# A change to a kernel

A Trainium2 kernel in Tile for eight cores. Each change is traced through the code before it is run; then its result is given, and at the end why.

## The inputs

From the reference program:

~~~python
D_MODEL = 1024
BATCH = 1
SEQ = 256
DEPTH = 1
MEM_LEN = 256
MEM_HEADS = 4
MEM_HEAD_DIM = D_MODEL // MEM_HEADS
A_HEADS = 8
A_HEAD_DIM = 64
A_WIDTH = A_HEADS * A_HEAD_DIM
MOBA_BLOCK = 256
MOBA_TOPK = 3
B_HEADS = 4
B_QK_DIM = 64
B_V_DIM = 2 * B_QK_DIM
B_QK_WIDTH = B_HEADS * 2 * B_QK_DIM
B_WIDTH = B_HEADS * B_V_DIM
MIX_WIDTH = A_WIDTH + B_WIDTH
IN_WIDTH = 3 * A_WIDTH + 2 * B_QK_WIDTH + B_WIDTH
IN_SPLITS = [A_WIDTH, 2 * A_WIDTH, 3 * A_WIDTH, 3 * A_WIDTH + B_QK_WIDTH, 3 * A_WIDTH + 2 * B_QK_WIDTH]
N_ATT_HEADS = A_HEADS + B_HEADS
REL_BUCKETS = 32
REL_MAX_DIST = 128
D_FF = -(-8 * D_MODEL // (3 * 256)) * 256
Q_BLOCK = 128
EPS = 1e-6
NEG_INF = -1e30
kernel_name = "hybrid_moba_diffattn_parallel_heads"
_drawn_inputs = setup_float32
def setup_float32(seed: int = 0) -> dict:
    key = jax.random.key(0)
    ks = jax.random.split(key, 24)
    f32 = jnp.float32
    def w(k, shape, fan_in):
        return jax.random.normal(k, shape, f32) * (fan_in ** -0.5)
    def gain(k, shape):
        return 1.0 + 0.02 * jax.random.normal(k, shape, f32)
    return {
        "x": jax.random.normal(ks[0], (BATCH, SEQ, D_MODEL), f32),
        "mem": jax.random.normal(ks[1], (BATCH, MEM_LEN, D_MODEL), f32),
        "mix_norm_g": gain(ks[2], (DEPTH, D_MODEL)),
        "w_in": w(ks[3], (DEPTH, D_MODEL, IN_WIDTH), D_MODEL),
        "moba_out_g": gain(ks[4], (DEPTH, A_WIDTH)),
        "diff_lambda": 0.1 * jax.random.normal(ks[5], (DEPTH, 4, B_QK_DIM), f32),
        "diff_subln_g": gain(ks[6], (DEPTH, B_V_DIM)),
        "w_out": w(ks[7], (DEPTH, MIX_WIDTH, D_MODEL), MIX_WIDTH),
        "rel_bias_table": 0.5 * jax.random.normal(ks[8], (REL_BUCKETS, N_ATT_HEADS), f32),
        "cross_norm_g": gain(ks[9], (DEPTH, D_MODEL)),
        "mem_norm_g": gain(ks[10], (DEPTH, D_MODEL)),
        "w_cq": w(ks[11], (DEPTH, D_MODEL, MEM_HEADS * MEM_HEAD_DIM), D_MODEL),
        "w_ck": w(ks[12], (DEPTH, D_MODEL, MEM_HEADS * MEM_HEAD_DIM), D_MODEL),
        "w_cv": w(ks[13], (DEPTH, D_MODEL, MEM_HEADS * MEM_HEAD_DIM), D_MODEL),
        "w_co": w(ks[14], (DEPTH, MEM_HEADS * MEM_HEAD_DIM, D_MODEL), MEM_HEADS * MEM_HEAD_DIM),
        "ffn_norm_g": gain(ks[15], (DEPTH, D_MODEL)),
        "w_gate": w(ks[16], (DEPTH, D_MODEL, D_FF), D_MODEL),
        "w_up": w(ks[17], (DEPTH, D_MODEL, D_FF), D_MODEL),
        "w_down": w(ks[18], (DEPTH, D_FF, D_MODEL), D_FF),
        "final_norm_g": gain(ks[19], (D_MODEL,)),
    }
def setup_float32(seed=0):
    import zlib
    import numpy as np
    out = dict(_drawn_inputs(seed))
    spreads = {}
    factors = {'moba_out_g': 5.146,
     'diff_subln_g': 5.799,
     'cross_norm_g': 8.0,
     'mem_norm_g': 8.0,
     'ffn_norm_g': 4.955,
     'final_norm_g': 2.853}
    for name, (base, spread) in spreads.items():
        noise = np.random.default_rng([zlib.crc32(name.encode()), seed]).standard_normal(out[name].shape)
        drawn = base * np.exp(spread * noise) if base else spread * noise
        out[name] = __import__('jax').numpy.asarray(drawn.astype(out[name].dtype))
    for name, factor in factors.items():
        out[name] = (out[name] * factor).astype(out[name].dtype)
    return out
def setup_inputs():
    return {k: jnp.asarray(v).astype(jnp.bfloat16) for k, v in setup_float32(0).items()}
~~~

## The kernel

This version passes the check below.

~~~python
import math
import ml_dtypes
import numpy as np
import concourse.bass as bass
from concourse import mybir
BF = mybir.dt.bfloat16
HF = mybir.dt.float16
F32 = mybir.dt.float32
Alu = mybir.AluOpType
Act = mybir.ActivationFunctionType
AX = mybir.AxisListType
ENG = mybir.EngineType
GROUPS = [list(range(8))]
ALL = ("core_a", "core_b", "hbm")
EPS = 1e-6
NEG = -1e30
LAMBDA_INIT = 0.8 - 0.6 * math.exp(0.0)
BUCKET_STARTS = list(range(17)) + [19, 21, 24, 27, 31, 35, 40, 46, 52, 59, 67, 77, 87, 99, 113]
FF = [(0, 128), (128, 128), (256, 96)]
def input_shard_spec():
    return {
        "w_in": (None, None, "hbm"),
        "mem": (None, None, ALL),
        "mem_norm_g": (None, ALL),
        "moba_out_g": (None, ("core_a", "core_b")),
        "w_out": (None, None, ALL),
        "w_cq": (None, None, ("core_a", "core_b")),
        "w_ck": (None, None, ("core_a", "core_b")),
        "w_cv": (None, None, ("core_a", "core_b")),
        "w_co": (None, None, ALL),
        "cross_norm_g": (None, ALL),
        "ffn_norm_g": (None, ALL),
        "w_gate": (None, None, ALL),
        "w_up": (None, None, ALL),
        "w_down": (None, ALL, None),
    }
def _bucket_onehot():
    oh = np.zeros((33, 512), np.float32)
    for j in range(512):
        d = 255 - j
        if d < 0:
            oh[32, j] = 1.0
        else:
            oh[max(b for b, s in enumerate(BUCKET_STARTS) if d >= s), j] = 1.0
    return oh.astype(ml_dtypes.bfloat16)
def _identities():
    eye = np.eye(128, dtype=np.float32)
    return np.concatenate([eye, eye[::-1]], axis=1).astype(ml_dtypes.bfloat16)
def _row_group_ones():
    key = np.arange(128) // 8
    return (key[:, None] == key[None, :]).astype(np.float32)
def kernel(tc, ins, outs):
    nc = tc.nc
    c_ident = nc.inline_tensor(_identities(), name="c_ident")
    c_onehot = nc.inline_tensor(_bucket_onehot(), name="c_onehot")
    c_rows = nc.inline_tensor(_row_group_ones(), name="c_rows")
    w_in = ins["w_in"][0].rearrange("(k p) n -> p k n", p=128)
    def kpn(name):
        return ins[name][0].rearrange("(k p) n -> p k n", p=128)
    with (
        tc.sbuf_pool(name="sb", bufs=1) as sb,
        tc.psum_pool(name="ps", bufs=1) as ps,
    ):
        def tl(shape, dt, name):
            return sb.tile(shape, dt, name=name)
        def psf(name):
            return ps.tile([128, 512], F32, name=name, tag="mm", bufs=5)
        def psm(name, dt=HF):
            return ps.tile([128, 1024], dt, name=name, tag="mm", bufs=5)
        def psr(name):
            return ps.tile([128, 512], F32, name=name, tag="tr", bufs=2)
        def psb(name, dt=HF):
            return ps.tile([128, 1024], dt, name=name, tag="tr", bufs=2)
        all1 = [tl([128, 8, 128], HF, f"all1{t}") for t in range(2)]
        sa1 = tl([128, 8, 2], F32, "sa1")
        mT = tl([128, 8, 256], HF, "mT")
        sam = tl([128, 8, 2], F32, "sam")
        all2 = tl([128, 8, 128], HF, "all2")
        sa2 = tl([128, 8, 2], F32, "sa2")
        all3 = [tl([128, 8, 128], HF, f"all3{j}") for j in range(2)]
        all4 = [tl([128, 8, 128], HF, f"all4{t}") for t in range(2)]
        sa4 = tl([128, 8, 2], F32, "sa4")
        red = [[tl([128, 8, 64], BF, f"red{t}{n}") for n in range(2)] for t in range(2)]
        fin = [tl([128, 1024], BF, "fin0")] + [tl([64, 1024], BF, f"fin1{h}") for h in range(2)]
        shared = [mT, sam, *all1, sa1, all2, sa2, *all3, *all4, sa4, *red[0], *red[1], *fin]
        with (
            tc.collective(replica_groups=GROUPS, sems=19, shared_outs=[a[:] for a in shared]) as cc,
            tc.manual_schedule(engines={ENG.PE, ENG.DVE, ENG.Activation, ENG.SP, ENG.Pool}),
            nc.allow_low_precision("row statistics travel as fp16 shares"),
        ):
            body(tc, nc, cc, sb, ps, tl, psf, psb, psm, psr, ins, outs, c_ident, c_onehot, c_rows, w_in, kpn,
                 mT, sam, all1, sa1, all2, sa2, all3, all4, sa4, red, fin)
def body(tc, nc, cc, sb, ps, tl, psf, psb, psm, psr, ins, outs, c_ident, c_onehot, c_rows, w_in, kpn,
         mT, sam, all1, sa1, all2, sa2, all3, all4, sa4, red, fin):
    sem_no = iter(range(19))
    def gather(dst, src, rearrange=None, sizes=None, repeat="R p f -> S p R f"):
        sem = cc.sems[next(sem_no)]
        if rearrange is None:
            inc = cc.remote_dma_broadcast_einops(dst, src, remote_sem=sem, repeat=repeat, **({"sizes": sizes} if sizes else {}))
        else:
            inc = cc.remote_dma_broadcast_einops(dst, src, remote_sem=sem, rearrange=rearrange, **({"sizes": sizes} if sizes else {}))
        cc.wait_inc(sem, inc, acquire=[dst])
    def after(inst, *others):
        for o in others:
            tc.add_manual_dep(inst.ins, o.ins.name,
                              mybir.DependencyInfo(mybir.DependencyClass.Sync, mybir.DependencyReason.DATA),
                              reason="keep this load behind the exchange")
    warm = tl([128, 512], BF, "warm")
    nc.vector.memset(warm[:], 0.0)
    tabt = tl([33, 12], BF, "tabt")
    nc.vector.memset(tabt[32:33, :], NEG)
    mh = tl([128, 2], F32, "mh")
    nc.vector.memset(mh[:], -0.5)
    epst = tl([128, 1], F32, "epst")
    nc.vector.memset(epst[:], EPS)
    scr = tl([128, 4], F32, "scr")
    def preload(func, i):
        nc.scalar.activation(scr[:, i:i + 1], epst[:], func)
    def spare(name):
        return ps.tile([128, 512], F32, name=name, tag="wup", bufs=1)
    wup = [spare("wup")]
    def warmup(n, cols=512):
        for i in range(n):
            nc.tensor.matmul(wup[0][:, 0:cols], warm[:, 0:128], warm[:, 0:cols], start=True, stop=True)
    xt = [tl([128, 1024], BF, f"xt{t}") for t in range(2)]
    idj = tl([128, 256], BF, "idj")
    ident, flip = idj[:, 0:128], idj[:, 128:256]
    onehot = tl([33, 512], BF, "onehot")
    grA = tl([9, 128], BF, "grA")
    mslab = tl([128, 2, 128], BF, "mslab")
    nc.sync.dma_start(out=xt[0][:], in_=ins["x"][0, 0:128, :])
    nc.scalar.dma_start(out=idj[:], in_=c_ident[:, :])
    nc.sync.dma_start(out=xt[1][:], in_=ins["x"][0, 128:256, :])
    nc.scalar.preload_act_table_set("natural_log_exp_and_others")
    nc.scalar.dma_start(out=tabt[0:32, :], in_=ins["rel_bias_table"][:, :])
    nc.scalar.dma_start(out=onehot[:], in_=c_onehot[:, :])
    nc.scalar.dma_start(out=mslab[:], in_=ins["mem"][0].rearrange("(p t) f -> p t f", t=2))
    nc.gpsimd.dma_start(out=grA[0:8, :], in_=ins["mix_norm_g"][0].rearrange("(k p) -> k p", p=128))
    nc.gpsimd.dma_start(out=grA[8:9, :], in_=ins["mem_norm_g"][:, :])
    grB = tl([4, 128], BF, "grB")
    lamb = tl([128, 256], BF, "lamb")
    nc.gpsimd.dma_start(out=grB[0:1, :], in_=ins["cross_norm_g"][:, :])
    nc.gpsimd.dma_start(out=grB[1:2, :], in_=ins["moba_out_g"][:, :])
    nc.gpsimd.dma_start(out=grB[2:3, :], in_=ins["diff_subln_g"][:, :])
    nc.gpsimd.dma_start(out=grB[3:4, :], in_=ins["ffn_norm_g"][:, :])
    nc.gpsimd.dma_start(out=lamb[:], in_=ins["diff_lambda"].rearrange("o a b -> o (a b)").broadcast_to([128, 256]))
    pid_s = nc.sync.partition_id()
    pair_s = pid_s // 2
    wq, wk, wv = (tl([128, 8, 128], BF, n) for n in ("wq", "wk", "wv"))
    nc.sync.dma_start(out=wq[:], in_=w_in[:, :, bass.ds(pair_s * 128, 128)])
    nc.sync.dma_start(out=wk[:], in_=w_in[:, :, bass.ds(pair_s * 128 + 512, 128)])
    pid_v = nc.vector.partition_id()
    half_v = pid_v % 2
    pid_p = nc.tensor.partition_id()
    ones_h = tl([128, 128], HF, "ones_h")
    nc.vector.memset(ones_h[:], 1.0)
    zer = tl([128, 8], F32, "zer")
    nc.vector.memset(zer[:], 0.0)
    ones_f = tl([128, 1], F32, "ones_f")
    nc.vector.memset(ones_f[:], 1.0)
    pay4 = [tl([128, 128], HF, f"pay4{t}") for t in range(2)]
    pay1 = [tl([128, 128], HF, f"pay1{t}") for t in range(2)]
    kinds = tl([128, 2], F32, "kinds")
    nc.vector.memset(kinds[:, 0:1], 0.0)
    nc.vector.memset(kinds[:, 1:2], 1.0)
    kind = tl([128, 1], F32, "kind")
    nc.vector.tensor_copy(kind[:], kinds[:, bass.ds(half_v, 1)])
    mhk = tl([128, 1], F32, "mhk")
    nc.vector.tensor_scalar(mhk[:], kind[:], -0.5, None, op0=Alu.mult)
    nkind = tl([128, 1], F32, "nkind")
    nc.vector.tensor_scalar(nkind[:], kind[:], -1.0, 1.0, op0=Alu.mult, op1=Alu.add)
    def power(dst, src, exponent, scale=1.0, bias=None):
        lg = tl([128, src.shape[1]], F32, "lg_" + dst.tensor.name)
        nc.scalar.activation(lg[:], src, Act.Ln, scale=scale, bias=0.0 if bias is None else bias)
        nc.scalar.activation(dst, lg[:], Act.Exp, scale=exponent)
    def mean_of_shares(out, sa, name, eps=EPS):
        n = sa.shape[1]
        j8 = tl([128, n], F32, name)
        nc.vector.scalar_tensor_tensor(j8[:], sa, eps / n, zer[:, 0:n], op0=Alu.add, op1=Alu.add, accum_out=out)
    warmup(3)
    junk = tl([128, 1024], BF, "junk")
    junkv = tl([128, 512], F32, "junkv")
    ss1 = tl([128, 2], F32, "ss1")
    r1 = tl([128, 2], F32, "r1")
    nc.scalar.activation(junk[:], xt[0][:], Act.Square, scale=1.0 / 32, accum_out=ss1[:, 0:1])
    nc.scalar.activation(junk[:], xt[1][:], Act.Square, scale=1.0 / 32, accum_out=ss1[:, 1:2])
    tabx = tl([33, 2, 4, 2], BF, "tabx")
    nc.vector.tensor_copy(tabx[:, :, :, 0], tabt[:, 0:8].rearrange("b (p m) -> b m p", m=2))
    nc.vector.tensor_copy(tabx[:, :, :, 1], tabt[:, 8:12].unsqueeze(1).broadcast_to([33, 2, 4]))
    tabs = tl([33, 2], BF, "tabs")
    nc.vector.tensor_copy(tabs[:].unsqueeze(2), tabx[:].rearrange("b m p k -> b m (p k)")[:, :, bass.ds(pid_v, 1)])
    def raw_transposes(src, tps, t, ks=range(8)):
        for k in ks:
            nc.tensor.transpose(tps[k // 4][:, (k % 4) * 256 + t * 128:(k % 4) * 256 + (t + 1) * 128],
                                src[t][:, k * 128:(k + 1) * 128], ident)
    def evac_scaled(dst, tps, g, parts):
        for eng, kk, a, b in parts:
            v_ = tps[kk][:, a * 256:b * 256].rearrange("p (k q) -> p k q", q=256)
            if eng == "v":
                nc.vector.tensor_tensor(dst[:, kk * 4 + a:kk * 4 + b, :], v_,
                                        g[:, kk * 4 + a:kk * 4 + b].unsqueeze(2).broadcast_to([128, b - a, 256]), op=Alu.mult)
            else:
                for k in range(a, b):
                    nc.scalar.activation(dst[:, kk * 4 + k, :], tps[kk][:, k * 256:(k + 1) * 256], Act.Copy,
                                         scale=g[:, kk * 4 + k:kk * 4 + k + 1])
    xT = tl([128, 8, 256], HF, "xT")
    tps = [psb(f"xtp{kk}", BF) for kk in range(2)]
    raw_transposes(xt, tps, 0)
    warmup(1)
    bps = [psf(f"bps{i}") for i in range(2)]
    for i in range(2):
        nc.tensor.matmul(bps[i][0:2, 0:256], tabs[:], onehot[:, i * 256:(i + 1) * 256], start=True, stop=True)
    gpa = psf("gpa")
    nc.tensor.matmul(gpa[:, 0:9], grA[:], ident[0:9, 0:9], start=True, stop=True)
    raw_transposes(xt, tps, 1)
    mtp = psm("mtp", BF)
    for t in range(2):
        nc.tensor.transpose(mtp[:, t * 128:(t + 1) * 128], mslab[:, t, :], ident)
    brow = tl([2, 512], BF, "brow")
    nc.vector.tensor_copy(brow[:, 0:256], bps[0][0:2, 0:256])
    nc.scalar.copy(brow[:, 256:512], bps[1][0:2, 0:256])
    gA = tl([128, 9], F32, "gA")
    nc.vector.tensor_copy(gA[:], gpa[:, 0:9])
    paym = tl([128, 256], HF, "paym")
    ssm = tl([128, 2], F32, "ssm")
    bias = [tl([128, 256], BF, f"bias{m}") for m in range(2)]
    for m in range(2):
        b0 = brow[m:m + 1, 0:384]
        (nc.sync, nc.gpsimd)[m].dma_start(out=bias[m][:], in_=bass.AP(b0.tensor, b0.offset, [list(b0.ap[0]), [1, 128], [1, 256]]))
    power(r1[:], ss1[:], -0.5, bias=epst[:])
    evac_scaled(xT, tps, gA, [("v", 0, 0, 2), ("a", 1, 0, 4), ("v", 0, 2, 4)])
    em = nc.scalar.activation(paym[:], mtp[:, 0:256], Act.Copy, scale=gA[:, 8:9])
    gather(mT[:], paym[:])
    nc.sync.dma_start(out=wv[:], in_=w_in[:, :, bass.ds(pair_s * 128 + 1024, 128)])
    wck = tl([128, 8, 256], BF, "wck")
    after(nc.sync.dma_start(out=wck[:], in_=kpn("w_ck")), em)
    wo = tl([128, 8, 128], BF, "wo")
    nc.sync.dma_start(out=wo[:], in_=kpn("w_out"))
    wcv = tl([128, 8, 256], BF, "wcv")
    nc.sync.dma_start(out=wcv[:], in_=kpn("w_cv"))
    lprod = tl([128, 2, 64], F32, "lprod")
    lv = lamb[:].rearrange("p (a b d) -> p a b d", a=2, b=2)
    nc.gpsimd.tensor_tensor(lprod[:], lv[:, :, 0, :], lv[:, :, 1, :], op=Alu.mult)
    r1dg = tl([128, 2, 128], HF, "r1dg")
    for t in range(2):
        nc.vector.tensor_scalar(r1dg[:, t, :], ident, r1[:, t:t + 1], None, op0=Alu.mult)
    for t in range(2):
        nc.vector.scalar_tensor_tensor(junkv[:, 0:128], mslab[:, t, :], 1.0 / 1024, mslab[:, t, :], op0=Alu.mult, op1=Alu.mult, accum_out=ssm[:, t:t + 1])
    gather(sam[:], ssm[:])
    ident_h = tl([128, 128], HF, "ident_h")
    nc.vector.tensor_copy(ident_h[:], ident)
    warmup(3)
    p_q = psf("p_q")
    for i, k in enumerate((0, 1, 4, 5, 2, 3, 6, 7)):
        nc.tensor.matmul(p_q[:, 0:256], wq[:, k, :], xT[:, k, :], start=(i == 0), stop=(i == 7))
    r1p = psf("r1p")
    nc.tensor.matmul(r1p[:, 0:256], ones_h[:], r1dg[:].rearrange("p t q -> p (t q)"), start=True, stop=True)
    r1b = tl([128, 256], F32, "r1b")
    nc.scalar.copy(r1b[:], r1p[:, 0:256])
    mixer = tl([128, 2, 2, 128], HF, "mixer")
    nc.gpsimd.tensor_copy(mixer[:, 0, 0, :], ident)
    nc.scalar.activation(mixer[:, 0, 1, :], ident, Act.Copy, scale=kind[:])
    p_k = psf("p_k")
    for k in range(8):
        nc.tensor.matmul(p_k[:, 0:256], wk[:, k, :], xT[:, k, :], start=(k == 0), stop=(k == 7))
    warmup(1)
    gpb = psf("gpb")
    nc.tensor.matmul(gpb[:, 0:4], grB[:], ident[0:4, 0:4], start=True, stop=True)
    qT = tl([128, 256], HF, "qT")
    nc.vector.scalar_tensor_tensor(qT[:], p_q[:, 0:256], 0.125, r1b[:], op0=Alu.mult, op1=Alu.mult)
    kT = tl([128, 256], HF, "kT")
    nc.vector.tensor_tensor(kT[:], p_k[:, 0:256], r1b[:], op=Alu.mult)
    lsum = tl([128, 2], F32, "lsum")
    nc.vector.reduce_sum(lsum[:], lprod[:], axis=AX.X)
    lexp = tl([128, 2], F32, "lexp")
    nc.scalar.activation(lexp[:], lsum[:], Act.Exp)
    nlam = tl([128, 1], F32, "nlam")
    nc.vector.scalar_tensor_tensor(nlam[:], lexp[:, 1:2], LAMBDA_INIT, lexp[:, 0:1], op0=Alu.subtract, op1=Alu.subtract)
    mix = tl([128, 2], F32, "mix")
    nc.vector.tensor_scalar(mix[:, 0:1], nlam[:], kind[:], None, op0=Alu.mult)
    nc.vector.tensor_scalar(mix[:, 1:2], nlam[:], kind[:], nkind[:], op0=Alu.mult, op1=Alu.add)
    for i in range(2):
        nc.scalar.activation(mixer[:, 1, i, :], ident, Act.Copy, scale=mix[:, i:i + 1])
    gB = tl([128, 4], F32, "gB")
    nc.vector.tensor_copy(gB[:], gpb[:, 0:4])
    g_cross, g_ffn = gB[:, 0:1], gB[:, 3:4]
    g_head = tl([128, 1], F32, "g_head")
    g_sub = tl([128, 1], F32, "g_sub")
    nc.gpsimd.tensor_scalar(g_sub[:], gB[:, 2:3], 1.0 - LAMBDA_INIT, kind[:], op0=Alu.mult, op1=Alu.mult)
    nc.gpsimd.tensor_scalar(g_head[:], gB[:, 1:2], nkind[:], g_sub[:], op0=Alu.mult, op1=Alu.add)
    units = [(m, t) for t in range(2) for m in range(2)]
    nmx = tl([128, 4], F32, "nmx")
    sm = tl([128, 4], F32, "sm")
    rs = tl([128, 4], F32, "rs")
    pr = tl([128, 4, 256], HF, "pr")
    dgs = tl([128, 4, 256], HF, "dgs")
    S = [psf(f"S{m}{t}") for m, t in units]
    for t in range(2):
        n = (t + 1) * 128
        for m in range(2):
            nc.tensor.matmul(S[2 * t + m][:, 0:n], qT[m * 64:(m + 1) * 64, t * 128:(t + 1) * 128], kT[m * 64:(m + 1) * 64, 0:n],
                             start=True, stop=False)
        for m in range(2):
            nc.tensor.matmul(S[2 * t + m][:, 0:n], flip, bias[m][:, 256 - n:256], start=False, stop=True)
    v = tl([128, 2, 128], HF, "v")
    p_v = psf("p_v")
    for t in range(2):
        for k in range(8):
            nc.tensor.matmul(p_v[:, t * 128:(t + 1) * 128], xT[:, k, t * 128:(t + 1) * 128], wv[:, k, :], start=(k == 0), stop=(k == 7))
    def softmax_rows(i, n):
        nc.vector.tensor_reduce(nmx[:, i:i + 1], S[i][:, 0:n], axis=AX.X, op=Alu.max, negate=True)
        nc.scalar.activation(pr[:, i, 0:n], S[i][:, 0:n], Act.Exp, bias=nmx[:, i:i + 1], accum_out=sm[:, i:i + 1])
    def mixers(t):
        nc.vector.reciprocal(rs[:, 2 * t:2 * t + 2], sm[:, 2 * t:2 * t + 2])
        for m in range(2):
            nc.vector.tensor_scalar(dgs[:, 2 * t + m, :], mixer[:, m, :, :].rearrange("p a b -> p (a b)"), rs[:, 2 * t + m:2 * t + m + 1], None, op0=Alu.mult)
    T = []
    def transposed(t):
        tT = [psf(f"tT{t}{kb}") for kb in range(t + 1)]
        for kb in range(t + 1):
            for m in range(2):
                nc.tensor.matmul(tT[kb][:, 0:256], pr[:, 2 * t + m, kb * 128:(kb + 1) * 128], dgs[:, 2 * t + m, :],
                                 start=(m == 0), stop=(m == 1))
        T.append(tl([128, t + 1, 2, 128], HF, f"T{t}"))
        return tT
    od = []
    def outputs(t):
        o_ = psf(f"od{t}")
        for i in range(2):
            for kb in range(t + 1):
                nc.tensor.matmul(o_[:, i * 64:(i + 1) * 64], T[t][:, kb, i, :], v[:, kb, i * 64:(i + 1) * 64], start=(kb == 0), stop=(kb == t))
        od.append(o_)
    ssd = tl([128, 2], F32, "ssd")
    lgd = tl([128, 1], F32, "lgd")
    rd = tl([128, 2], F32, "rd")
    odn = tl([128, 2, 128], HF, "odn")
    def squares(t):
        nc.scalar.activation(junk[:, t * 128:(t + 1) * 128], od[t][:, 0:128], Act.Square, scale=128 ** -0.5, accum_out=ssd[:, t:t + 1])
        if t == 0:
            nc.scalar.activation(lgd[:], ssd[:, 0:1], Act.Ln, bias=epst[:])
        else:
            power(rd[:, 1:2], ssd[:, 1:2], mhk[:], bias=epst[:])
    oT = []
    def scaled_heads(t):
        nc.vector.tensor_scalar(odn[:, t, :], od[t][:, 0:128], rd[:, t:t + 1], None, op0=Alu.mult)
        oT.append(psm(f"odT{t}"))
        nc.tensor.transpose(oT[t][:, 0:128], odn[:, t, :], ident_h[:])
    def send_heads(t):
        e = nc.vector.tensor_scalar(pay1[t][:], oT[t][:, 0:128], g_head[:], None, op0=Alu.mult)
        gather(all1[t][:], pay1[t][:])
        return e
    va = tl([128, 2], F32, "va")
    ra = tl([128, 2], F32, "ra")
    vm_ = tl([128, 2], F32, "vm_")
    rm = tl([128, 2], F32, "rm")
    radg = tl([128, 2, 128], HF, "radg")
    rmdg = tl([128, 2, 128], HF, "rmdg")
    rab = tl([128, 256], F32, "rab")
    rmb = tl([128, 256], F32, "rmb")
    kc = tl([128, 2, 256], HF, "kc")
    vc = tl([128, 2, 256], HF, "vc")
    def keys(a, b):
        for k in range(a, b):
            for j in range(2):
                nc.tensor.matmul(p_kc[j][:, 0:256], wck[:, k, j * 128:(j + 1) * 128], mT[:, k, :], start=(k == 0), stop=(k == 7))
    def mem_values(t, ks=range(8)):
        for k in ks:
            nc.tensor.matmul(p_vc[t][:, 0:256], mT[:, k, t * 128:(t + 1) * 128], wcv[:, k, :], start=(k == 0), stop=(k == 7))
    softmax_rows(0, 128)
    softmax_rows(1, 128)
    softmax_rows(2, 256)
    softmax_rows(3, 256)
    mixers(0)
    nc.scalar.activation(v[:, 0, :], p_v[:, 0:128], Act.Copy, scale=r1[:, 0:1])
    tT0 = transposed(0)
    mixers(1)
    nc.scalar.copy(T[0][:].rearrange("p a b c -> p (a b c)"), tT0[0][:, 0:256])
    nc.scalar.activation(v[:, 1, :], p_v[:, 128:256], Act.Copy, scale=r1[:, 1:2])
    warmup(1, 256)
    outputs(0)
    squares(0)
    nc.vector.tensor_reduce(vm_[:], sam[:].rearrange("p r t -> p t r"), axis=AX.X, op=Alu.add)
    tT1 = transposed(1)
    nc.vector.tensor_copy(T[1][:, 0, :, :].rearrange("p b c -> p (b c)"), tT1[0][:, 0:256])
    nc.scalar.copy(T[1][:, 1, :, :].rearrange("p b c -> p (b c)"), tT1[1][:, 0:256])
    nc.scalar.activation(rd[:, 0:1], lgd[:], Act.Exp, scale=mhk[:])
    p_kc = [psr(f"p_kc{j}") for j in range(2)]
    keys(0, 1)
    outputs(1)
    squares(1)
    gather(sa1[:], ssd[:])
    keys(1, 3)
    scaled_heads(0)
    e1a = send_heads(0)
    keys(3, 7)
    scaled_heads(1)
    nc.vector.tensor_reduce(va[:], sa1[:, 0:8:2, :].rearrange("p h t -> p t h"), axis=AX.X, op=Alu.add)
    power(ra[:], va[:], -0.5, scale=0.25, bias=epst[:])
    power(rm[:], vm_[:], -0.5, bias=epst[:])
    keys(7, 8)
    e1 = send_heads(1)
    for t in range(2):
        nc.vector.tensor_scalar(radg[:, t, :], ident, ra[:, t:t + 1], None, op0=Alu.mult)
    for t in range(2):
        nc.vector.tensor_scalar(rmdg[:, t, :], ident, rm[:, t:t + 1], None, op0=Alu.mult)
    wcq = tl([128, 8, 256], BF, "wcq")
    after(nc.sync.dma_start(out=wcq[:], in_=kpn("w_cq")), e1)
    wg = tl([128, 8, 352], BF, "wg")
    wu = tl([128, 8, 352], BF, "wu")
    pb = [psf(f"pb{t}") for t in range(2)]
    for t in range(2):
        nc.tensor.matmul(pb[t][:, 0:128], xt[t][:, bass.ds(pid_p * 128, 128)], ident, start=True, stop=False)
    pa = [psf(f"pa{t}") for t in range(2)]
    rap = psf("rap")
    x1T = tl([128, 2, 128], HF, "x1T")
    pay2 = tl([128, 4, 2, 128], HF, "pay2")
    pas = tl([128, 256], F32, "pas")
    def heads_out(t):
        for h in range(4):
            nc.tensor.matmul(pa[t][:, 0:128], wo[:, h, :], all1[t][:, 2 * h, :], start=(h == 0), stop=(h == 3))
        for h in range(4):
            nc.tensor.matmul(pb[t][:, 0:128], wo[:, 4 + h, :], all1[t][:, 2 * h + 1, :], start=False, stop=(h == 3))
    def scaled_part(t):
        r = slice(t * 128, (t + 1) * 128)
        nc.vector.tensor_tensor(pas[:, r], pa[t][:, 0:128], rab[:, r], op=Alu.mult)
    def whole(t):
        nc.vector.tensor_tensor(x1T[:, t, :], pas[:, t * 128:(t + 1) * 128], pb[t][:, 0:128], op=Alu.add)
    nc.tensor.matmul(rap[:, 0:256], ones_h[:], radg[:].rearrange("p t q -> p (t q)"), start=True, stop=True)
    nc.scalar.copy(rab[:], rap[:, 0:256])
    heads_out(0)
    nc.tensor.matmul(rap[:, 256:512], ones_h[:], rmdg[:].rearrange("p t q -> p (t q)"), start=True, stop=True)
    nc.scalar.copy(rmb[:], rap[:, 256:512])
    heads_out(1)
    scaled_part(0)
    whole(0)
    scaled_part(1)
    e2b = nc.scalar.activation(pay2[:, :, 0, :], x1T[:, 0, :].unsqueeze(1).broadcast_to([128, 4, 128]), Act.Copy, scale=g_cross)
    whole(1)
    e2 = nc.vector.tensor_scalar(pay2[:, :, 1, :], x1T[:, 1, :].unsqueeze(1).broadcast_to([128, 4, 128]), g_cross, None, op0=Alu.mult)
    gather(all2[:], pay2[:].rearrange("p a b q -> p (a b) q"), rearrange="R p S f -> S p R f")
    sq2 = tl([128, 2, 128], F32, "sq2")
    nc.scalar.activation(sq2[:], x1T[:], Act.Square, scale=0.5)
    p_vc = [psf(f"p_vc{t}") for t in range(2)]
    mem_values(0)
    nc.vector.tensor_tensor(kc[:, 0, :], p_kc[0][:, 0:256], rmb[:], op=Alu.mult)
    nc.scalar.activation(vc[:, 0, :], p_vc[0][:, 0:256], Act.Copy, scale=rm[:, 0:1])
    p_sq = psf("p_sq")
    for t in range(2):
        nc.tensor.matmul(p_sq[:, t:t + 1], sq2[:, t, :], ones_f[:], start=True, stop=True)
    ss2 = tl([128, 2], F32, "ss2")
    nc.vector.tensor_copy(ss2[:], p_sq[:, 0:2])
    gather(sa2[:], ss2[:])
    nc.vector.tensor_tensor(kc[:, 1, :], p_kc[1][:, 0:256], rmb[:], op=Alu.mult)
    mem_values(1, range(6))
    wco = tl([128, 4, 2, 128], BF, "wco")
    after(nc.sync.dma_start(out=wco[:], in_=ins["w_co"][0].rearrange("(h p j) n -> p h j n", p=128, j=2)), e2, e2b)
    nc.sync.dma_start(out=wg[:, 0:4, :], in_=kpn("w_gate")[:, 0:4, :])
    nc.sync.dma_start(out=wg[:, 4:8, :], in_=kpn("w_gate")[:, 4:8, :])
    for i in range(2):
        nc.sync.dma_start(out=wu[:, i * 4:(i + 1) * 4, :], in_=kpn("w_up")[:, i * 4:(i + 1) * 4, :])
    v2 = tl([128, 1], F32, "v2")
    mean_of_shares(v2[:], sa2[:, :, bass.ds(half_v, 1)].rearrange("p r o -> p (r o)"), "j82", eps=256 * EPS)
    r2s = tl([128, 1], F32, "r2s")
    qc = tl([128, 2, 128], HF, "qc")
    p_qc = [psf(f"p_qc{j}") for j in range(2)]
    for j in range(2):
        for k in range(8):
            nc.tensor.matmul(p_qc[j][:, 0:128], wcq[:, k, j * 128:(j + 1) * 128], all2[:, k, :], start=(k == 0), stop=(k == 7))
        if j == 0:
            nc.scalar.copy(qc[:, 0, :], p_qc[0][:, 0:128])
            power(r2s[:], v2[:], -0.5)
        else:
            nc.vector.tensor_copy(qc[:, 1, :], p_qc[1][:, 0:128])
    mem_values(1, range(6, 8))
    sc = psf("sc")
    for j in range(2):
        nc.tensor.matmul(sc[:, 0:256], qc[:, j, :], kc[:, j, :], start=(j == 0), stop=(j == 1))
    warmup(3)
    nc.scalar.activation(vc[:, 1, :], p_vc[1][:, 0:256], Act.Copy, scale=rm[:, 1:2])
    nmc = tl([128, 1], F32, "nmc")
    nc.vector.tensor_reduce(nmc[:], sc[:, 0:256], axis=AX.X, op=Alu.max, negate=True)
    nms = tl([128, 1], F32, "nms")
    nc.vector.tensor_tensor(nms[:], nmc[:], r2s[:], op=Alu.mult)
    pc = tl([128, 256], HF, "pc")
    smc = tl([128, 1], F32, "smc")
    nc.scalar.activation(pc[:], sc[:, 0:256], Act.Exp, bias=nms[:], scale=r2s[:], accum_out=smc[:])
    rsc = tl([128, 1], F32, "rsc")
    nc.vector.reciprocal(rsc[:], smc[:])
    dgc = tl([128, 128], HF, "dgc")
    nc.vector.tensor_scalar(dgc[:], ident, rsc[:], None, op0=Alu.mult)
    pcT = tl([128, 2, 128], HF, "pcT")
    tC = [psb(f"tC{kb}") for kb in range(2)]
    for kb in range(2):
        nc.tensor.transpose(tC[kb][:, 0:128], pc[:, kb * 128:(kb + 1) * 128], ident_h[:])
    rsp = psf("rsp")
    nc.tensor.matmul(rsp[:, 0:128], ones_h[:], dgc[:], start=True, stop=True)
    nc.scalar.copy(pcT[:, 0, :], tC[0][:, 0:128])
    nc.vector.tensor_copy(pcT[:, 1, :], tC[1][:, 0:128])
    rsb = tl([128, 128], F32, "rsb")
    nc.scalar.copy(rsb[:], rsp[:, 0:128])
    pay3 = [tl([128, 128], HF, f"pay3{j}") for j in range(2)]
    vcj = vc[:].rearrange("p t (d j) -> p t j d", j=2)
    ocs = [psf(f"oc{j}") for j in range(2)]
    e3s = []
    for j in range(2):
        for kb in range(2):
            nc.tensor.matmul(ocs[j][:, 0:128], vcj[:, kb, j, :], pcT[:, kb, :], start=(kb == 0), stop=(kb == 1))
        e3s.append(nc.vector.tensor_tensor(pay3[j][:], ocs[j][:, 0:128], rsb[:], op=Alu.mult))
        gather(all3[j][:], pay3[j][:])
    e3, e3b = e3s
    sel = tl([128, 2, 512], HF, "sel")
    nc.vector.memset(sel[:], 0.0)
    nc.vector.tensor_copy(sel[:, :, bass.ds(pid_v * 64, 64)], ident.rearrange("p (n f) -> p n f", n=2))
    preload(Act.Silu, 1)
    px2 = [psf(f"px2{t}") for t in range(2)]
    for t in range(2):
        nc.tensor.matmul(px2[t][:, 0:128], ident_h[:], x1T[:, t, :], start=True, stop=False)
    warmup(7)
    for j in range(2):
        for t in range(2):
            for h in range(4):
                nc.tensor.matmul(px2[t][:, 0:128], wco[:, h, j, :], all3[j][:, 2 * h + t, :],
                                 start=False, stop=(j == 1 and h == 3))
    x2T = tl([128, 2, 128], HF, "x2T")
    sq4 = tl([128, 2, 128], F32, "sq4")
    e4 = nc.vector.tensor_scalar(pay4[0][:], px2[0][:, 0:128], g_ffn, None, op0=Alu.mult)
    e4b = nc.scalar.activation(pay4[1][:], px2[1][:, 0:128], Act.Copy, scale=g_ffn)
    for t in range(2):
        gather(all4[t][:], pay4[t][:])
    nc.scalar.activation(sq4[:, 1, :], px2[1][:, 0:128], Act.Square, scale=1.0 / 32)
    nc.scalar.activation(sq4[:, 0, :], px2[0][:, 0:128], Act.Square, scale=1.0 / 32)
    for t in range(2):
        nc.vector.tensor_copy(x2T[:, t, :], px2[t][:, 0:128])
    p_s4 = psr("p_s4")
    for t in (1, 0):
        nc.tensor.matmul(p_s4[:, t:t + 1], sq4[:, t, :], ones_f[:], start=True, stop=True)
    ss4s = tl([128, 2], F32, "ss4s")
    nc.vector.tensor_copy(ss4s[:], p_s4[:, 0:2])
    gather(sa4[:], ss4s[:])
    wdn = tl([128, 3, 1024], BF, "wdn")
    after(nc.sync.dma_start(out=wdn[:, 0:2, :], in_=ins["w_down"][0, 0:256, :].rearrange("(k p) n -> p k n", p=128)), e4, e4b)
    nc.sync.dma_start(out=wdn[0:96, 2, :], in_=ins["w_down"][0, 256:352, :])
    rowg = tl([128, 128], F32, "rowg")
    nc.sync.dma_start(out=rowg[:], in_=c_rows[:, :])
    g4 = tl([128, 128], BF, "g4")
    nc.sync.dma_start(out=g4[:], in_=ins["final_norm_g"].rearrange("(q f) -> q f", q=8).unsqueeze(0).broadcast_to([16, 8, 128]))
    pds = [[[psf(f"pd{t}{n}")] for n in range(2)] for t in range(2)]
    pds[1][1].append(spare("pd11b"))
    for t in range(2):
        for n in range(2):
            for h, pd in enumerate(pds[t][n]):
                m = 512 // len(pds[t][n])
                nc.tensor.matmul(pd[:, 0:m], x2T[:, t, :], sel[:, n, h * m:(h + 1) * m], start=True, stop=False)
    hid = tl([128, 2, 352], BF, "hid")
    part = tl([128, 2, 2, 512], BF, "part")
    r3 = [tl([128, 1], F32, f"r3{t}") for t in range(2)]
    pgu = [[None, None], [None, None]]
    def gate_up(t, i):
        w = (wg, wu)[i]
        p = pgu[t][i] = psr(f"p{'gu'[i]}{t}")
        for k in range(8):
            nc.tensor.matmul(p[:, 0:352], all4[t][:, k, :], w[:, k, :], start=(k == 0), stop=(k == 7))
    def norm3(t):
        v3 = tl([128, 1], F32, f"v3{t}")
        mean_of_shares(v3[:], sa4[:, :, t], f"j83{t}")
        nc.gpsimd.tensor_tensor(r3[t][:], v3[:], mh[:, 0:1], op=Alu.pow)
    def act(t):
        pg, pu = pgu[t]
        sg = tl([128, 352], F32, f"sg{t}")
        nc.scalar.activation(sg[:], pg[:, 0:352], Act.Silu, scale=r3[t][:])
        nc.vector.scalar_tensor_tensor(hid[:, t, :], pu[:, 0:352], r3[t][:], sg[:], op0=Alu.mult, op1=Alu.mult)
    hTs = []
    def flip_hidden(t):
        hp = psm(f"hp{t}", BF)
        for i, (f0, fn) in enumerate(FF):
            nc.tensor.transpose(hp[0:fn, i * 128:(i + 1) * 128], hid[:, t, f0:f0 + fn], ident)
        hT = tl([128, 3, 128], BF, f"hT{t}")
        nc.vector.tensor_copy(hT[:, 0:2, :].rearrange("p a b -> p (a b)"), hp[:, 0:256])
        nc.vector.tensor_copy(hT[0:96, 2, :], hp[0:96, 256:384])
        hTs.append(hT)
    wdq = wdn[:].rearrange("p i (q n f) -> p i n q f", q=8, n=2)
    def down(t, n):
        last = t == 1 and n == 1
        for h, pd in enumerate(pds[t][n]):
            m = 512 // len(pds[t][n])
            nq = m // 64
            for i, (f0, fn) in enumerate(FF):
                nc.tensor.matmul(pd[:, 0:m].rearrange("p (q f) -> p q f", f=64), hTs[t][0:fn, i, :],
                                 wdq[0:fn, i, n, h * nq:(h + 1) * nq, :], start=False, stop=(i == 2))
            dst = part[:, t, n, h * m:(h + 1) * m]
            if n == 0 or (last and h == 0):
                nc.vector.tensor_copy(dst, pd[:, 0:m])
            else:
                nc.scalar.copy(dst, pd[:, 0:m])
        gather(red[t][n][:], part[:, t, n, :], rearrange="R (S a) (q f) -> S (a q) R f", sizes={"q": 8, "a": 16})
    norm3(0)
    gate_up(0, 0)
    gate_up(0, 1)
    act(0)
    norm3(1)
    gate_up(1, 0)
    flip_hidden(0)
    gate_up(1, 1)
    act(1)
    preload(Act.Abs_reciprocal_sqrt, 2)
    down(0, 0)
    flip_hidden(1)
    down(0, 1)
    down(1, 0)
    down(1, 1)
    ss4 = [tl([128, 1], F32, f"ss4{t}") for t in range(2)]
    r4 = [tl([128, 1], F32, f"r4{t}") for t in range(2)]
    xg = [tl([128, 128], F32, f"xg{t}") for t in range(2)]
    y = [tl([128, 128], BF, f"y{t}") for t in range(2)]
    x3 = [psf(f"x3{t}") for t in range(2)]
    def fold(t, n):
        for r in range(8):
            nc.tensor.matmul(x3[t][:, n * 64:(n + 1) * 64], ident, red[t][n][:, r, :], start=(r == 0), stop=(r == 7))
    def finish(t):
        nc.scalar.activation(junk[:, 0:128], x3[t][:, 0:128], Act.Square, scale=1.0 / 32, accum_out=ss4[t][:])
        nc.vector.tensor_tensor(xg[t][:], x3[t][:, 0:128], g4[:], op=Alu.mult)
        ssr = psf(f"ssr{t}")
        nc.tensor.matmul(ssr[:, 0:1], rowg[:], ss4[t][:], start=True, stop=True)
        nc.scalar.activation(r4[t][:], ssr[:, 0:1], Act.Abs_reciprocal_sqrt, bias=epst[:])
        nc.scalar.activation(y[t][:], xg[t][:], Act.Copy, scale=r4[t][:])
        pieces = [(fin[0], slice(0, 128))] if t == 0 else [(fin[1 + h], slice(h * 64, (h + 1) * 64)) for h in range(2)]
        for dst, rows in pieces:
            gather(dst[:], y[t][rows, :], repeat="R (a q) f -> S (R a) (q f)", sizes={"q": 8})
    for t in range(2):
        for n in range(2):
            fold(t, n)
        finish(t)
    nc.sync.dma_start(out=outs[0][0, 0:128, :], in_=fin[0][:])
    for h in range(2):
        nc.sync.dma_start(out=outs[0][0, 128:256, :].rearrange("(r h a) f -> h r a f", r=8, h=2)[h], in_=fin[1 + h][:])
~~~

## The check

Each version is built for the chip and then run in the instruction-level simulator with its race detector on. The run must end, and the outputs must be finite and agree with the reference within bounds. A version can fail by a data race, a semaphore race, a deadlock, NaN or inf, wrong values, a read of memory that it has not written, or a refusal by the build. The simulator fills memory that was never written with NaN and refuses most reads of bytes that still belong to an earlier tile. Tile gives a tile its slot at its first write; tiles of one tag take their slots in the order in which the code first writes them, while other ready work may be reordered; a deadlock over slots is found when the kernel is built.

## Change 1, to the kernel above

~~~diff
--- before.py
+++ after.py
@@ -156,7 +156,7 @@
     nc.vector.memset(ones_h[:], 1.0)
     zer = tl([128, 8], F32, "zer")
     nc.vector.memset(zer[:], 0.0)
-    ones_f = tl([128, 1], F32, "ones_f")
+    ones_f = tl([128, 1], BF, "ones_f")
     nc.vector.memset(ones_f[:], 1.0)
     pay4 = [tl([128, 128], HF, f"pay4{t}") for t in range(2)]
     pay1 = [tl([128, 128], HF, f"pay1{t}") for t in range(2)]
@@ -223,6 +223,10 @@
     nc.vector.tensor_copy(gA[:], gpa[:, 0:9])
     paym = tl([128, 256], HF, "paym")
     ssm = tl([128, 2], F32, "ssm")
+    lprod = tl([128, 2, 64], F32, "lprod")
+    lv = lamb[:].rearrange("p (a b d) -> p a b d", a=2, b=2)
+    nc.gpsimd.tensor_tensor(lprod[:], lv[:, :, 0, :], lv[:, :, 1, :], op=Alu.mult)
+    gather(mT[:], paym[:])
     bias = [tl([128, 256], BF, f"bias{m}") for m in range(2)]
     for m in range(2):
         b0 = brow[m:m + 1, 0:384]
@@ -230,7 +234,6 @@
     power(r1[:], ss1[:], -0.5, bias=epst[:])
     evac_scaled(xT, tps, gA, [("v", 0, 0, 2), ("a", 1, 0, 4), ("v", 0, 2, 4)])
     em = nc.scalar.activation(paym[:], mtp[:, 0:256], Act.Copy, scale=gA[:, 8:9])
-    gather(mT[:], paym[:])
     nc.sync.dma_start(out=wv[:], in_=w_in[:, :, bass.ds(pair_s * 128 + 1024, 128)])
     wck = tl([128, 8, 256], BF, "wck")
     after(nc.sync.dma_start(out=wck[:], in_=kpn("w_ck")), em)
@@ -238,9 +241,6 @@
     nc.sync.dma_start(out=wo[:], in_=kpn("w_out"))
     wcv = tl([128, 8, 256], BF, "wcv")
     nc.sync.dma_start(out=wcv[:], in_=kpn("w_cv"))
-    lprod = tl([128, 2, 64], F32, "lprod")
-    lv = lamb[:].rearrange("p (a b d) -> p a b d", a=2, b=2)
-    nc.gpsimd.tensor_tensor(lprod[:], lv[:, :, 0, :], lv[:, :, 1, :], op=Alu.mult)
     r1dg = tl([128, 2, 128], HF, "r1dg")
     for t in range(2):
         nc.vector.tensor_scalar(r1dg[:, t, :], ident, r1[:, t:t + 1], None, op0=Alu.mult)
@@ -258,8 +258,12 @@
     r1b = tl([128, 256], F32, "r1b")
     nc.scalar.copy(r1b[:], r1p[:, 0:256])
     mixer = tl([128, 2, 2, 128], HF, "mixer")
+    lsum = tl([128, 2], F32, "lsum")
+    nc.vector.reduce_sum(lsum[:], lprod[:], axis=AX.X)
     nc.gpsimd.tensor_copy(mixer[:, 0, 0, :], ident)
     nc.scalar.activation(mixer[:, 0, 1, :], ident, Act.Copy, scale=kind[:])
+    lexp = tl([128, 2], F32, "lexp")
+    nc.scalar.activation(lexp[:], lsum[:], Act.Exp)
     p_k = psf("p_k")
     for k in range(8):
         nc.tensor.matmul(p_k[:, 0:256], wk[:, k, :], xT[:, k, :], start=(k == 0), stop=(k == 7))
@@ -270,10 +274,6 @@
     nc.vector.scalar_tensor_tensor(qT[:], p_q[:, 0:256], 0.125, r1b[:], op0=Alu.mult, op1=Alu.mult)
     kT = tl([128, 256], HF, "kT")
     nc.vector.tensor_tensor(kT[:], p_k[:, 0:256], r1b[:], op=Alu.mult)
-    lsum = tl([128, 2], F32, "lsum")
-    nc.vector.reduce_sum(lsum[:], lprod[:], axis=AX.X)
-    lexp = tl([128, 2], F32, "lexp")
-    nc.scalar.activation(lexp[:], lsum[:], Act.Exp)
     nlam = tl([128, 1], F32, "nlam")
     nc.vector.scalar_tensor_tensor(nlam[:], lexp[:, 1:2], LAMBDA_INIT, lexp[:, 0:1], op0=Alu.subtract, op1=Alu.subtract)
     mix = tl([128, 2], F32, "mix")
@@ -438,7 +438,7 @@
     whole(1)
     e2 = nc.vector.tensor_scalar(pay2[:, :, 1, :], x1T[:, 1, :].unsqueeze(1).broadcast_to([128, 4, 128]), g_cross, None, op0=Alu.mult)
     gather(all2[:], pay2[:].rearrange("p a b q -> p (a b) q"), rearrange="R p S f -> S p R f")
-    sq2 = tl([128, 2, 128], F32, "sq2")
+    sq2 = tl([128, 2, 128], BF, "sq2")
     nc.scalar.activation(sq2[:], x1T[:], Act.Square, scale=0.5)
     p_vc = [psf(f"p_vc{t}") for t in range(2)]
     mem_values(0)
@@ -522,35 +522,37 @@
                 nc.tensor.matmul(px2[t][:, 0:128], wco[:, h, j, :], all3[j][:, 2 * h + t, :],
                                  start=False, stop=(j == 1 and h == 3))
     x2T = tl([128, 2, 128], HF, "x2T")
-    sq4 = tl([128, 2, 128], F32, "sq4")
+    sq4 = tl([128, 2, 128], BF, "sq4")
     e4 = nc.vector.tensor_scalar(pay4[0][:], px2[0][:, 0:128], g_ffn, None, op0=Alu.mult)
     e4b = nc.scalar.activation(pay4[1][:], px2[1][:, 0:128], Act.Copy, scale=g_ffn)
     for t in range(2):
         gather(all4[t][:], pay4[t][:])
+    pds = [[[psf(f"pd{t}{n}")] for n in range(2)] for t in range(2)]
+    pds[1][1].append(spare("pd11b"))
+    def residual(t):
+        for n in range(2):
+            for h, pd in enumerate(pds[t][n]):
+                m = 512 // len(pds[t][n])
+                nc.tensor.matmul(pd[:, 0:m], x2T[:, t, :], sel[:, n, h * m:(h + 1) * m], start=True, stop=False)
+    nc.vector.tensor_copy(x2T[:, 0, :], px2[0][:, 0:128])
+    nc.vector.tensor_copy(x2T[:, 1, :], px2[1][:, 0:128])
     nc.scalar.activation(sq4[:, 1, :], px2[1][:, 0:128], Act.Square, scale=1.0 / 32)
     nc.scalar.activation(sq4[:, 0, :], px2[0][:, 0:128], Act.Square, scale=1.0 / 32)
-    for t in range(2):
-        nc.vector.tensor_copy(x2T[:, t, :], px2[t][:, 0:128])
+    residual(0)
     p_s4 = psr("p_s4")
     for t in (1, 0):
         nc.tensor.matmul(p_s4[:, t:t + 1], sq4[:, t, :], ones_f[:], start=True, stop=True)
     ss4s = tl([128, 2], F32, "ss4s")
-    nc.vector.tensor_copy(ss4s[:], p_s4[:, 0:2])
+    e4c = nc.vector.tensor_copy(ss4s[:], p_s4[:, 0:2])
     gather(sa4[:], ss4s[:])
+    residual(1)
     wdn = tl([128, 3, 1024], BF, "wdn")
-    after(nc.sync.dma_start(out=wdn[:, 0:2, :], in_=ins["w_down"][0, 0:256, :].rearrange("(k p) n -> p k n", p=128)), e4, e4b)
+    after(nc.sync.dma_start(out=wdn[:, 0:2, :], in_=ins["w_down"][0, 0:256, :].rearrange("(k p) n -> p k n", p=128)), e4, e4b, e4c)
     nc.sync.dma_start(out=wdn[0:96, 2, :], in_=ins["w_down"][0, 256:352, :])
     rowg = tl([128, 128], F32, "rowg")
     nc.sync.dma_start(out=rowg[:], in_=c_rows[:, :])
     g4 = tl([128, 128], BF, "g4")
     nc.sync.dma_start(out=g4[:], in_=ins["final_norm_g"].rearrange("(q f) -> q f", q=8).unsqueeze(0).broadcast_to([16, 8, 128]))
-    pds = [[[psf(f"pd{t}{n}")] for n in range(2)] for t in range(2)]
-    pds[1][1].append(spare("pd11b"))
-    for t in range(2):
-        for n in range(2):
-            for h, pd in enumerate(pds[t][n]):
-                m = 512 // len(pds[t][n])
-                nc.tensor.matmul(pd[:, 0:m], x2T[:, t, :], sel[:, n, h * m:(h + 1) * m], start=True, stop=False)
     hid = tl([128, 2, 352], BF, "hid")
     part = tl([128, 2, 2, 512], BF, "part")
     r3 = [tl([128, 1], F32, f"r3{t}") for t in range(2)]
@@ -610,7 +612,6 @@
     down(1, 1)
     ss4 = [tl([128, 1], F32, f"ss4{t}") for t in range(2)]
     r4 = [tl([128, 1], F32, f"r4{t}") for t in range(2)]
-    xg = [tl([128, 128], F32, f"xg{t}") for t in range(2)]
     y = [tl([128, 128], BF, f"y{t}") for t in range(2)]
     x3 = [psf(f"x3{t}") for t in range(2)]
     def fold(t, n):
@@ -618,11 +619,10 @@
             nc.tensor.matmul(x3[t][:, n * 64:(n + 1) * 64], ident, red[t][n][:, r, :], start=(r == 0), stop=(r == 7))
     def finish(t):
         nc.scalar.activation(junk[:, 0:128], x3[t][:, 0:128], Act.Square, scale=1.0 / 32, accum_out=ss4[t][:])
-        nc.vector.tensor_tensor(xg[t][:], x3[t][:, 0:128], g4[:], op=Alu.mult)
         ssr = psf(f"ssr{t}")
         nc.tensor.matmul(ssr[:, 0:1], rowg[:], ss4[t][:], start=True, stop=True)
         nc.scalar.activation(r4[t][:], ssr[:, 0:1], Act.Abs_reciprocal_sqrt, bias=epst[:])
-        nc.scalar.activation(y[t][:], xg[t][:], Act.Copy, scale=r4[t][:])
+        nc.vector.scalar_tensor_tensor(y[t][:], x3[t][:, 0:128], r4[t][:], g4[:], op0=Alu.mult, op1=Alu.mult)
         pieces = [(fin[0], slice(0, 128))] if t == 0 else [(fin[1 + h], slice(h * 64, (h + 1) * 64)) for h in range(2)]
         for dst, rows in pieces:
             gather(dst[:], y[t][rows, :], repeat="R (a q) f -> S (R a) (q f)", sizes={"q": 8})
~~~

### Trace

1. The diff, hunk by hunk:
 - `ones_f` turns from F32 to BF, [128,1].
 - The `lprod` multiply on GpSimd, and `gather(mT[:], paym[:])`, move above the `bias` DMAs. The old gather after `em` and the old `lprod` block are removed.
 - `lsum` moves above the mixer copies and `lexp` follows them, both ahead of `p_k`. Their old lines go.
 - `sq2` turns BF, and `sq4` turns BF.
 - `pds` (tag "mm", plus `spare` on tag "wup") is now created before the squares. `residual(0)` and `residual(1)` surround the `p_s4` matmuls. The `x2T` copies are moved ahead. `e4c` joins the `after` of `wdn`.
 - `xg` is removed. `y[t]` now comes from one VectorE `scalar_tensor_tensor`.

2. `ones_f`: its readers are `nc.tensor.matmul(p_sq[:, t:t + 1], sq2[:, t, :], ones_f[:], ...)` and the `p_s4` matmul. Both stationary operands, `sq2` and `sq4`, become BF in the same diff, so each matmul has two 2-byte operands. The value 1.0 is exact in bf16. Each square is rounded by at most about 2^-9 relative, and 128 of them are summed in fp32 for a norm. This is small beside the other bf16 roundings, and the shapes are unchanged: 128 by 128 stationary, one moving column. No fault here.

3. `lprod`: who writes `lamb`? `nc.gpsimd.dma_start(out=lamb[:], ...)` stands far above, so the multiply has a recorded writer before it. The GpSimd operands are all SBUF. Its only reader, `reduce_sum(lsum[:], lprod[:])`, still comes later. GpSimd now waits for the `lamb` load before issuing the `bias[1]` load; the `lamb` load needs nothing after it, so there is no cycle. It closes on timing alone.

4. The moved gather. Order in the new text:
 - `paym = tl([128, 256], HF, "paym")`
 - `ssm = ...`, then the `lprod` lines
 - `gather(mT[:], paym[:])`
 - the `bias` loop with two DMAs
 - `power(r1[:], ...)`, `evac_scaled(xT, ...)`
 - `em = nc.scalar.activation(paym[:], mtp[:, 0:256], Act.Copy, scale=gA[:, 8:9])`
 
 Does any line write `paym` before the gather? The name occurs at `tl`, in the gather and in `em`. `tl` only returns `sb.tile(...)` and writes nothing. `em` is the sole writer, and it is now below.

5. Could the gather defer its read? The helper calls `cc.remote_dma_broadcast_einops(dst, src, remote_sem=sem, repeat=repeat)` at once and then `cc.wait_inc(sem, inc, acquire=[dst])`. It is not a closure run later, and `src` is the `paym[:]` access itself. Dependencies come from access history in the order of tracing. With the read traced first, the edge between the two is write-after-read: `em` has to wait for the send, and the send has no edge to `em`. No `after` line names the gather; `after(..., em)` holds only the `wck` load behind `em`. Under `manual_schedule` nothing printed turns the pair round.

6. What does the send read? `paym` has pool `bufs=1` and its own tag, so it shares no slot. No earlier tile data and no memset fills its 512 bytes per partition. A slot comes with the first write, and at the gather there has been none. So the source is either unplaced at that moment or 128 by 512 bytes that were never written. On all eight cores the same line runs, so all eight shares of `mT` would be bad. This is true of every schedule, since the read is ahead of the only write.

7. How would it show? If the source check catches the access, it is a read of unwritten memory. If it were let through, NaN would arrive in `mT[:, r, :]`, which `keys` reads. The unwritten read precedes that NaN. Could it be a hang instead? The semaphore increment does not depend on the value, and between the two only `em` waits for the other, so no cycle follows from the printed lines.

8. Semaphore numbering: `gather` takes `next(sem_no)`. `mT` is still the first call and `sam` the second. Total: 1 (mT) + 1 (sam) + 1 (sa1) + 2 (all1) + 1 (all2) + 1 (sa2) + 2 (all3) + 2 (all4) + 1 (sa4) + 4 (red) + 3 (fin) = 19, equal to `sems=19`. No semaphore is shared by two gathers.

9. `lsum` and `lexp`: `reduce_sum` on VectorE reads `lprod`, written earlier. `lexp` reads `lsum`. `nlam` still follows both. Exp is in the set already used for power. Nothing opens.

10. `pds` and slots. Tag "mm" has 5. At `residual(0)` the live tiles are `px2[0]`, `px2[1]`, then `pd00`, `pd01`: four. `residual(1)` writes `pd10` (fifth) and `pd11` (sixth, needing a `px2` slot back). Does anything that reads `px2` wait on a later PE instruction? The readers are `e4`, `e4b`, two `x2T` copies and two squares, all traced before `residual(0)` and needing only the `px2` matmuls. They finish freely, so no cycle. `p_s4` is on tag "tr", where `tC` has been read.

11. `residual(t)` reads `x2T[:, t, :]`, written by the copies just above, and `sel`, written before. For t=1, n=1, `pds[1][1]` has two tiles and m=256, so slices 0:256 and 256:512 in two separate banks. Each pd's first matmul has start=True; `down` later adds with start=False. `pd11b` reuses the "wup" slot after the last `warmup(7)`, as its tag allows. The move is clean.

12. `e4c` in `after`: the `wdn` load waits for a VectorE copy of `p_s4`, whose matmuls read `sq4` and `ones_f` and stand behind `residual(0)` on PE. Nothing there needs `wdn`. No cycle.

13. `finish`: in0 is `x3[t]` in PSUM, in1 `g4` in SBUF, and `r4[t]` is an F32 [128,1] pointer. That is one PSUM tensor input, legal by the Trainium skill's page "PSUM — Partial Sum Buffer". The result is (x3·r4)·g4, the same product, written as BF to SBUF. The removed `xg` has no reader left.

14. Weighing: every place but one closes. The remaining one is `gather(mT[:], paym[:])` standing above `em`, the only writer of `paym`. It is certain on every schedule and comes before any NaN it could spread. The forecast is a read of memory that was never written.

Verdict before the run: it reads memory that it has not written, or goes out of bounds (chance of passing: 3 in 100).

### Result

The version read memory that it had not written, or went out of bounds.

~~~text
concourse.bass_interp.WorkerFailure: Worker process crashed during simulation: 1 (exit code 1), 2 (exit code 1), 4 (exit code 1), 5 (exit code 1), 8 (exit code 1)
Worker 1 raised RuntimeError: Attempt to read data for sbuf tensor paym_234 (id: 61) accessed memory that's uninitialized
(The other workers' errors are in this exception's `raised`, and on stderr.)
~~~

## Trying a fix

Step 4 found it, with steps 5 and 6: "paym_234" is the tile that the moved `gather(mT[:], paym[:])` sends before `em`, its only writer. Worker 1 and id 61 belong to that read. The send must again be traced after `em`; `lprod` can stay early.

~~~diff
--- before.py
+++ after.py
@@ -227,5 +227,4 @@
     lv = lamb[:].rearrange("p (a b d) -> p a b d", a=2, b=2)
     nc.gpsimd.tensor_tensor(lprod[:], lv[:, :, 0, :], lv[:, :, 1, :], op=Alu.mult)
-    gather(mT[:], paym[:])
     bias = [tl([128, 256], BF, f"bias{m}") for m in range(2)]
     for m in range(2):
@@ -235,4 +234,5 @@
     evac_scaled(xT, tps, gA, [("v", 0, 0, 2), ("a", 1, 0, 4), ("v", 0, 2, 4)])
     em = nc.scalar.activation(paym[:], mtp[:, 0:256], Act.Copy, scale=gA[:, 8:9])
+    gather(mT[:], paym[:])
     nc.sync.dma_start(out=wv[:], in_=w_in[:, :, bass.ds(pair_s * 128 + 1024, 128)])
     wck = tl([128, 8, 256], BF, "wck")
~~~

The send then reads `paym` behind its writer, through a recorded read-after-write edge. The count stays at 19 semaphores, `mT` still takes the first and `sam` the second, and no space is added. What the first fault may have hidden is the early `residual` with five "mm" slots, the bf16 squares and the fused last product. Each has its writers and releases earlier in the text, so a pass is likely. Chance of passing: 92 in 100.

The patched version passed the check.

The pass confirms that the order of the send and `em` was the fault and that the rest of change 1, early `lprod` included, holds in the simulator; the patched version was not run on a chip. The patch cures the fault. It gives up the send's place ahead of the `bias` loads, `power` and `evac_scaled`. Moving `em` up instead, between the tile call of `paym` and the send, would also put the writer first and keep that place; that version was not run.

## Why change 1 failed

The deciding rule comes from Tile's dependency tracking: a read takes its data from writes traced before it, and a write traced later only waits for the read. The `cc.wait_inc` in `gather` delays later users of `mT` and does nothing for the source. Before the change the send stood directly below `em`, and that order alone protected it.

A chip would be harmed too: with no edge from `em` to the send, every core would push whatever bytes `paym` held, and the memory keys and values would be built from them. That run was not made.

The trace in hindsight. The forecast was right. Step 4 decided it and step 5 gave the direction of the edge; both hold. The size in step 6 is right: 256 HF elements are 512 bytes per partition, over 128 partitions. Recounted, the 19 gathers in step 8 match `sems=19`. Step 2 gives the bf16 rounding of a square as at most about 2^-9 relative; with 8 significant bits it is at most about 2^-8, and the patched version passed with these bf16 squares. Step 5 left open whether the builder might turn the pair round, and step 6 whether the source is unplaced; the result settles both: the kernel was built and the read was attempted on a placed tensor. Step 7's NaN was not reached. The slot count in step 10 and the operand check in step 13 agree with the patched version, which keeps those lines and passed.

To carry over. When a change moves a read, such as a cross-core send, or the write that fills its source, check that the write still stands above the read in the traced code.
